# A change to a kernel

A Trainium2 kernel in raw Bass. Each change is traced through the code before it is run; then its result is given, and at the end why.

## The inputs

From the reference program:

~~~python
D_MODEL = 1024
BATCH = 1
SEQ = 512
DEPTH = 2
HEAD_DIM = 64
N_GROUP_HEADS = 4
GROUP_WIDTH = N_GROUP_HEADS * HEAD_DIM
MIX_WIDTH = 4 * GROUP_WIDTH
MLA_Q_RANK = 256
MLA_KV_RANK = 128
MLA_NOPE = 64
MLA_ROPE = 32
MLA_V = 64
SWA_KV_HEADS = 2
SWA_WINDOW = 128
IDX_HEADS = 8
IDX_DIM = 32
DSA_TOPK = 256
FOX_HEADS = 4
D_FF = 4 * D_MODEL
ROPE_THETA = 10000.0
Q_BLOCK = 128
EPS = 1e-6
IN_SPLITS = (
    MLA_Q_RANK, MLA_KV_RANK, MLA_ROPE,
    GROUP_WIDTH, SWA_KV_HEADS * HEAD_DIM, SWA_KV_HEADS * HEAD_DIM,
    GROUP_WIDTH, GROUP_WIDTH, GROUP_WIDTH, IDX_HEADS * IDX_DIM, IDX_DIM, IDX_HEADS,
    GROUP_WIDTH, GROUP_WIDTH, GROUP_WIDTH, FOX_HEADS,
)
IN_WIDTH = sum(IN_SPLITS)
DEPTH_2 = 1
HEADS_PER_GROUP = 8
ATTN_GROUPS = ((128, 1), (512, 4), (2048, 16))
N_GROUPS = len(ATTN_GROUPS)
N_ATTN_HEADS = N_GROUPS * HEADS_PER_GROUP
ATTN_WIDTH = HEADS_PER_GROUP * HEAD_DIM
QKV_WIDTH = N_GROUPS * 3 * ATTN_WIDTH
BLOCK = 128
POOL_WINDOWS = (2, 4, 8, 16)
def setup_inputs(seed=0):
    out = dict(first_inputs(seed))
    for name, value in second_inputs(seed + 1).items():
        if name != "x":
            out[name + "_2"] = value
    return out
def setup_inputs(seed=0):
    import zlib
    import numpy as np
    out = dict(_drawn_inputs(seed))
    spreads = {}
    factors = {'mla_q_norm': 8.0,
     'mla_kv_norm': 6.039,
     'swa_sinks': 8.0,
     'fox_b_f': 2.867,
     'norm_g_2': 3.683,
     'b_ada_2': 8.0,
     'pool_scale_2': 3.308}
    for name, (base, spread) in spreads.items():
        noise = np.random.default_rng([zlib.crc32(name.encode()), seed]).standard_normal(out[name].shape)
        drawn = base * np.exp(spread * noise) if base else spread * noise
        out[name] = __import__('jax').numpy.asarray(drawn.astype(out[name].dtype))
    for name, factor in factors.items():
        out[name] = (out[name] * factor).astype(out[name].dtype)
    return out
~~~

## The kernel

This version passes the check below. Parts that the changes do not touch are left out, as marked.

~~~python
from contextlib import ExitStack
import itertools
import math
import numpy as np
import concourse.bass as bass
from concourse import mybir
F32 = mybir.dt.float32
F32R = mybir.dt.float32r
BF16 = mybir.dt.bfloat16
ALU = mybir.AluOpType
ACT = mybir.ActivationFunctionType
AX = mybir.AxisListType
P = 128
D_MODEL = 1024
SEQ = 512
DEPTH = 2
TT = SEQ // P
KT = D_MODEL // P
# ... lines 19 to 21 left out
HEADS = 4
HD = 64
# ... lines 24 to 27 left out
NEG = -1e30
# ... lines 29 to 39 left out
HALF_K = KT // 2
RAW_SLOTS = 4
SPLIT_SLOTS = 2
JOB_IDX, JOB_A, JOB_B, JOB_C, JOB_D, JOB_V = range(6)
# ... lines 44 to 46 left out
FFN_JOB = OUT_JOB + 2
FFN_GROUPS = 4
GROUP_JOBS = 4
LAYER_JOBS = FFN_JOB + FFN_GROUPS * GROUP_JOBS
LAYER_UNITS = TT * LAYER_JOBS
# ... lines 52 to 55 left out
LAYER_TR = TR_NORM2 + KT
# ... lines 57 to 68 left out
    at, pt = qk_units(0), {}
# ... lines 70 to 79 left out
QK_NO, PT_NO, LAYER_TURNS = number_turns()
# ... lines 81 to 86 left out
SIDE = ([("L",)] + [("U", t) for t in range(TT)] + [("K",)]
# ... lines 88 to 94 left out
    at = {}
# ... lines 96 to 112 left out
def spread(first, end, count):
    return {pos: (pos - first + 1) * count // (end - first) - (pos - first) * count // (end - first)
            for pos in range(first, end)}
HOSTED = {JOB_IDX: {}, JOB_A: {18: 3, 21: 1, 25: 1, 29: 1},
# ... lines 117 to 120 left out
LAYER_SC = NB + NI
LAYER_OV = NI
EARLY_ROUNDS = 2 * ROUNDS
EARLY_STEPS = side_steps(1, NS + 1)
# ... lines 125 to 132 left out
def mask_tables():
    i, j = np.arange(P)[:, None], np.arange(P)[None, :]
    before = np.where(j > i, 0.0, NEG)
# ... lines 136 to 138 left out
B2_GROUPS = (1, 2, 0)
# ... lines 140 to 145 left out
PACK = B2_H * HD + 2 * B2_H
POOL_WINDOWS = (2, 4, 8, 16)
PAD = 16
D_ATTN = B2_H * HD
COL_QKV = 0
COL_Z = 3 * 3 * D_ATTN
COL_U = COL_Z + D_ATTN
COL_ZP = COL_U + 512
# ... lines 154 to 160 stand in the diff
ADA_TILES = KT // FFN_GROUPS
ADA_PARTS = 3 * ADA_TILES
UNIT0 = DEPTH * LAYER_UNITS
# ... lines 164 to 166 left out
SC0 = DEPTH * LAYER_SC
OV0 = DEPTH * LAYER_OV
TOTAL_PIECES = PIECE0 + 2 * (OUT2 + 2)
assert TOTAL_PIECES % RAW_SLOTS == 0
def unit2(job):
    return UNIT0 + TT * job + TT * max(0, job - BRANCH if job < OUT2 else 2)
def piece2(job):
    return PIECE0 + 2 * job
def items2(g):
    if g:
        return [(g, m, 0, 4, 1) for m in range(TT)]
    return [(g, m, 2 * a, 2, 2 if m else 1) for m in range(TT) for a in range(2)]
ITEMS2 = {g: items2(g) for g in B2_GROUPS}
# ... lines 180 to 187 stand in the diff
        step = dil if g < 2 else STRIDE
        for u in range(SKEW):
            n = (2 * P - 1 - u) * step
            if n < 0 or n % dil or n // dil > win // dil:
                hot[NUM_BUCKETS, g, u] = 1.0
                continue
# ... lines 194 to 216 left out
UNITS_CREDIT, PAIR_CREDIT, IDX_CREDIT = TT, 2, 4
# ... lines 218 to 220 left out
        self.eng, self.sem, self.n = eng, sem, 0
    def done(self, ins):
        self.n += 1
        ins.then_inc(self.sem, 1)
        self.eng.wait_ge(self.sem, self.n)
# ... lines 226 to 228 left out
class Room:
    def __init__(self, nc, at):
        self.nc, self.at = nc, at
    def place(self, name, shape, dt=F32):
        t = self.nc.alloc_sbuf_tensor_at(name, shape, dt, offset=self.at)
        self.at += -(-(2 if dt == BF16 else 4) * math.prod(shape[1:]) // 32) * 32
        return t
def build(nc, A, out):
    ctx = ExitStack()
    with ctx:
        def sem(name):
            return ctx.enter_context(nc.semaphore(name))
# ... lines 241 to 249 left out
        X = base.place("X", [P, TT, D_MODEL])
# ... lines 251 to 253 left out
        masks = base.place("masks", [P, 5 * P])
        window, causal, upto = masks[:, 0:2 * P], masks[:, P:2 * P], masks[:, 2 * P:3 * P]
        ones, ident = masks[:, 3 * P:4 * P], masks[:, 4 * P:5 * P]
# ... lines 257 to 271 left out
        room = Room(nc, hT_at)
        h_hi, h_lo = room.place("h_hi", [P, KT, SEQ], F32R), room.place("h_lo", [P, KT, SEQ], F32R)
        free_at = room.at
        room = Room(nc, hT_at)
# ... lines 276 to 279 left out
        room = Room(nc, free_at)
# ... lines 281 to 315 left out
        room = Room(nc, xn_at)
# ... lines 317 to 321 left out
        w_ada = Room(nc, free_at).place("w_ada", [P, ADA_TILES, 3 * D_MODEL])
        room = Room(nc, free_at)
        xn2 = room.place("xn2", [P, TT, D_MODEL])
        room = Room(nc, room.at + 8 * D_MODEL)
# ... lines 326 to 344 stand in the diff
        mod_b, mod = room.place("mod_b", [P, 2 * KT]), room.place("mod", [P, 2 * KT])
        norm_col, pool_gain = room.place("norm_col", [P, KT]), room.place("pool_gain", [P, 4])
        halves = room.place("halves", [P, 2, 2, TT])
        var2, root2, rstd2, newton2 = (room.place(n, [P, 2, TT]) for n in ("var2", "root2", "rstd2", "newton2"))
        inv_count = room.place("inv_count", [P, len(POOL_WINDOWS), PAD])
        head_max, head_neg, head_sum = (
            room.place(n, [P, 3, TT, B2_H]) for n in ("head_max", "head_neg", "head_sum"))
        best, part_a, part_b = (room.place(n, [P, TT, B2_H]) for n in ("best", "part_a", "part_b"))
        G = ctx.enter_context(nc.psum_tensor("G", [P, 4, 512], F32))
        S = ctx.enter_context(nc.psum_tensor("S", [P, 4, 512], F32))
# ... lines 355 to 362 left out
        bank_filled, bank_drained = sem("bank_filled"), sem("bank_drained")
        tr_filled, tr_drained = sem("tr_filled"), sem("tr_drained")
# ... lines 365 to 369 left out
        small_filled, small_drained = sem("small_filled"), sem("small_drained")
        idx_filled, idx_drained = sem("idx_filled"), sem("idx_drained")
        score_filled, score_drained = sem("score_filled"), sem("score_drained")
        o_filled, o_drained = sem("o_filled"), sem("o_drained")
# ... lines 374 to 389 left out
        mod_filled, mod_taken, scaled_ready = sem("mod_filled"), sem("mod_taken"), sem("scaled_ready")
        half_squared, xn2_ready = sem("half_squared"), sem("xn2_ready")
        x_added = sem("x_added")
        x_scaled, hot_loaded, pool_w_loaded = sem("x_scaled"), sem("hot_loaded"), sem("pool_w_loaded")
# ... lines 394 to 405 stand in the diff
                c0 = {Z_JOB: COL_Z, U_JOB: COL_U, ZP_JOB: COL_ZP, GATE_JOBS: COL_GA, GATE_JOBS + 1: COL_GA + 512,
                      GATE_JOBS + 2: COL_GP, GATE_JOBS + 3: COL_GP + 512}[job]
                w, k0 = A["w_in_2"], half * HALF_K
            elif job < OUT2:
                w, c0, k0 = A["w_pool_br_2"] if half else A["w_attn_br_2"], 512 * (job - BRANCH), 0
# ... lines 411 to 416 left out
        def second_params(sp):
            sp.wait_ge(tr_drained, TR0 + PAIR_CREDIT)
# ... lines 419 to 426 left out
            ):
                sp.dma_start(dst, src, allow_slow_non_contiguous=True).then_inc(b2_loaded, 16)
        def second_loads(sp):
            for job in range(OUT2 + 2):
# ... lines 431 to 434 left out
                if job == QKV:
                    sp.wait_ge(xn2_ready, TT)
                    sp.wait_ge(skew_saved, 16)
# ... lines 438 to 458 stand in the diff
            return v.rearrange("p (n w) -> p n w", w=P if g else 2 * P)
        def second_scalar(act, split_high, square_sums, square_roots):
            def ahead(job, half):
                c = 2 * (job + 1) + half
                s = c % RAW_SLOTS
                act.wait_ge(raw_loaded[s], DEPTH * LAYER_LOADS[s] + 16 * (c // RAW_SLOTS + 1))
                if half:
                    act.wait_ge(bank_filled, unit2(job + 1))
                elif BRANCH <= job < OUT2:
                    act.wait_ge(bank_filled, unit2(job) + TT)
# ... lines 469 to 478 stand in the diff
                    act.wait_ge(scaled_ready, TT * half + t + 1)
                    for n, rows in enumerate((xn2, X)):
                        k = 2 * (TT * half + t) + n
                        if k >= 2:
                            act.wait_ge(half_squared, k - 1)
                        act.activation(h_full[:, n, :], rows[:, t, at], ACT.Square,
                                       accum_out=halves[:, half, n, t:t + 1]).then_inc(half_squared, 1)
# ... lines 486 to 488 left out
            for k in range(KT):
                act.wait_ge(tr_filled, TR2_NORM + k + 1)
                if k >= 2:
# ... lines 492 to 537 stand in the diff
                ahead(job, 1)
            for j in range(2):
                at = slice(512 * j, 512 * j + 512)
                for t in range(TT):
                    act.wait_ge(x_added, TT * j + t + 1)
                    act.activation(xn2[:, t, at], X[:, t, at], ACT.Square, accum_out=halves[:, j, 0, t:t + 1]
# ... lines 544 to 547 left out
        def second_vector(dve, step, root, normal_rows):
            def mean_square(t):
# ... lines 550 to 552 left out
                dve.tensor_scalar(var[:, one], sumsq[:, one], 1.0 / D_MODEL, EPS, ALU.mult, ALU.add).then_inc(var_ready, 1)
# ... lines 554 to 579 left out
            for k in range(KT):
                dve.wait_ge(full_ready, k + 1)
                step.done(dve.tensor_copy(h_hi[:, k, :], h_full[:, k % 2, :]))
                dve.tensor_tensor(h_lo[:, k, :], h_full[:, k % 2, :], h_hi[:, k, :].bitcast(F32),
                                  ALU.subtract).then_inc(tr_drained, 1)
            def row_maxima(g, i):
                it = item_base(g) + i
                _, m, tile0, tiles, blocks = ITEMS2[g][i]
                dve.wait_ge(score_filled, SC0 + it + 1)
# ... lines 589 to 595 left out
                ins.then_inc(score_drained, 1)
                dve.wait_ge(score_drained, SC0 + it + 1 + PAIR_CREDIT)
                for e in range(2):
                    heads = slice(2 * tile0 + e, 2 * (tile0 + tiles) + e - 1, 2)
                    ins = dve.tensor_reduce(head_max[:, g, m, heads], own(g, by_tile(g, prob2[:, it % 2, e, :]), blocks),
                                            AX.X, ALU.max)
                step.done(ins)
# ... lines 603 to 624 stand in the diff
            def combine(no, m_a, d_a, m_b, d_b, last):
                step.done(dve.tensor_tensor(best[:], m_a, m_b, ALU.max))
                dve.tensor_tensor(part_a[:], m_a, best[:], ALU.subtract)
                dve.tensor_tensor(part_b[:], m_b, best[:], ALU.subtract).then_inc(combine_max, 1)
                dve.wait_ge(combine_exp, no)
# ... lines 630 to 637 left out
                else:
                    dve.tensor_copy(sum_a[:, :, om], best[:])
                for rows, part in ((sum_a, part_a), (sum_b, part_b)):
                    for t in range(TT):
                        ins = dve.tensor_tensor(heads_of(rows[:, t, ov]), heads_of(rows[:, t, ov]),
# ... lines 643 to 710 stand in the diff
            dve.engine_nop().then_inc(split_ready, 1)
# ... lines 712 to 722 stand in the diff
                    step.done(dve.tensor_tensor(a, a, b, ALU.add))
                    two_parts(h_hi[:, 4 * e + t, :], h_lo[:, 4 * e + t, :], a).then_inc(split_ready, 1)
            for j in range(2):
                for t in range(TT):
                    dve.wait_ge(bank_filled, unit2(OUT2 + j) + t + 1)
                    n, at = t % 2, slice(512 * j, 512 * j + 512)
                    tmp = win[:, n, PAD:]
                    dve.tensor_tensor(tmp, G[:, t, :], gate_row[:, at], ALU.mult).then_inc(bank_drained, 1)
                    dve.wait_ge(bank_drained, unit2(OUT2 + j) + t + 1 + UNITS_CREDIT)
                    dve.tensor_tensor(X[:, t, at], X[:, t, at], tmp, ALU.add).then_inc(x_added, 1)
# ... lines 733 to 740 left out
        def second_tensor(pe, three, product, in_rows, in_columns, turn_rows, turn_unit):
            def all_drained(job):
                pe.wait_ge(bank_drained, unit2(job) + UNITS_CREDIT)
# ... lines 744 to 751 left out
            ins.then_inc(mod_filled, 1)
            pe.wait_ge(tr_drained, TR2_NORM + PAIR_CREDIT)
            pe.wait_ge(mod_ready, 1)
            for t in range(TT):
                pe.wait_ge(xn2_ready, t + 1)
                for k in range(HALF_K):
                    if t == 0 and k == 1:
                        pe.wait_ge(mod_taken, 1)
                    ins = pe.transpose(S[:, k, P * t:P * t + P], xn2[:, t, P * k:P * k + P], ident)
                    if t == TT - 1:
                        ins.then_inc(tr_filled, 1)
            turn_rows(TR2_NORM, lambda k, t: xn2[:, t, P * k:P * k + P], HALF_K, KT)
# ... lines 764 to 840 stand in the diff
                for half, (hi, lo) in enumerate(((at_hi, at_lo), (pt_hi, pt_lo))):
                    pe.wait_ge(low_ready, piece2(BRANCH + e) + half + 1 + RAW_SLOTS)
                    for t in range(TT):
                        unit = unit2(BRANCH + e) + TT * half + t
                        pe.wait_ge(bank_drained, unit + 1)
# ... lines 846 to 848 left out
                        ins.then_inc(bank_filled, 1)
            for j in range(2):
                product(unit2(OUT2 + j), piece2(OUT2 + j), in_rows(h_hi, h_lo), inputs_ready=lambda half:
                        pe.wait_ge(split_ready, 1 + TT * (1 + (half or j))))
# ... lines 853 to 886 left out
        def _(sp):
            def cols(w, l, half, c0, c1, k0=0):
                rows = slice((k0 + half * HALF_K) * P, (k0 + (half + 1) * HALF_K) * P)
# ... lines 890 to 896 left out
            for l in range(DEPTH):
# ... lines 898 to 945 left out
                def group_loads(g):
                    for c in range(2 * GROUP_JOBS):
# ... lines 948 to 957 left out
                        if c == 4 and l == DEPTH - 1:
                            sp.wait_ge(ada_free, g + 1)
                            rows = slice(ADA_TILES * g * P, ADA_TILES * (g + 1) * P)
# ... lines 961 to 972 left out
        def _(pool):
# ... lines 974 to 976 left out
            def split_low(number, c):
                pool.wait_ge(high_ready, number + 1)
                for k in range(0, HALF_K, 2):
                    part = slice(k, k + 2)
# ... lines 981 to 1038 left out
                def ahead(job, half):
                    c = 2 * (job + 1) + half
                    s = c % RAW_SLOTS
                    upto = loads_upto(c) if job + 1 < FFN_JOB else LOADS_TO_GROUPS[s] + 16
                    split_high(c, l * LAYER_LOADS[s] + upto, jobs + (job + 1))
# ... lines 1044 to 1171 left out
                def take_probs(i):
                    width = P * len(key_tiles(i))
                    act.wait_ge(turn_filled, turns + (PT_NO[i, 1] + 1))
                    if i >= 2:
                        act.wait_ge(o_filled, item0 + (i - 1))
                    act.activation(probT[:, i % 2, 1, 0:width], G[:, 1, 0:width], ACT.Copy).then_inc(odd_drained, 1)
# ... lines 1178 to 1468 left out
                def row_maxima(i):
                    width, half = P * len(key_tiles(i)), i % 2
                    dve.wait_ge(score_filled, score0 + (i + 1))
                    dve.tensor_reduce(neg_max[:, half, :], S[:, 2 * half:2 * half + 2, 0:width], AX.X, ALU.max,
                                      negate=True).then_inc(neg_max_ready, 1)
# ... lines 1474 to 1476 left out
                def take_probs(i):
                    width = P * len(key_tiles(i))
                    dve.wait_ge(turn_filled, turns + (PT_NO[i, 0] + 1))
                    if i >= 2:
                        dve.wait_ge(o_filled, item0 + (i - 1))
                    dve.tensor_copy(probT[:, i % 2, 0, 0:width], G[:, 0, 0:width]).then_inc(even_drained, 1)
# ... lines 1483 to 1488 left out
                def take_output(i):
                    p, qt = ITEMS[i]
                    g, hp = PAIRS[p]
                    q = slice(P * qt, P * qt + P)
                    dve.wait_ge(o_filled, item0 + (i + 1))
                    dve.tensor_copy(mixed(g, hp)[:, q], G[:, 2 + i % 2, 0:P]).then_inc(o_drained, 1)
# ... lines 1495 to 1579 left out
            def product(unit, number, operands, n=512, inputs_ready=None, between=None, hosted=None):
                for half in range(2):
                    if inputs_ready:
                        inputs_ready(half)
                    pe.wait_ge(low_ready, number + (half + 1 + RAW_SLOTS))
                    for t in range(TT):
                        if half == 0:
                            pe.wait_ge(bank_drained, unit + (t + 1))
                        for kk in range(HALF_K):
                            ins = three(G[:, t, 0:n], *operands(t, half * HALF_K + kk, half, kk),
                                        half == 0 and kk == 0, half == 1 and kk == HALF_K - 1)
                            if kk == HALF_K - 1:
                                if half:
                                    ins.then_inc(bank_filled, 1)
                                elif t == TT - 1:
                                    ins.then_inc(half_used, 1)
                            if hosted:
                                hosted(16 * half + HALF_K * t + kk)
                    if half == 0 and between:
                        between()
            def in_rows(hi, lo, n=512):
                return lambda t, k, s, kk: (hi[:, k, P * t:P * t + P], lo[:, k, P * t:P * t + P],
                                            w_hi[:, s, kk, 0:n], w_lo[:, s, kk, 0:n])
            def in_columns(hi, lo):
                return lambda t, k, s, kk: (w_hi[:, s, kk, P * t:P * t + P], w_lo[:, s, kk, P * t:P * t + P],
                                            hi[:, k, :], lo[:, k, :])
            def turn_unit(tr, bank, parts):
                pe.wait_ge(tr_drained, tr + 1)
                turn(bank, parts)
# ... lines 1609 to 1803 left out
                def give_probs(i):
                    pe.wait_ge(prob_scaled, item0 + (i + 1))
                    for e in range(2):
                        no = PT_NO[i, e]
                        turn_free(no)
                        for b in range(len(key_tiles(i))):
                            ins = pe.transpose(G[:, no % 2, P * b:P * b + P], prob[:, i % 2, e, P * b:P * b + P], ident)
                        ins.then_inc(turn_filled, 1)
                def values(p, e, kb):
                    g, hp = PAIRS[p]
                    if g == "A":
                        return mla_v[:, kb, HD * (2 * hp + e):HD * (2 * hp + e) + HD]
                    at = HD * (2 * hp + e) + (256 if g == "D" else 0)
                    return rows_v[:, kb, at:at + HD]
                def give_output(i):
                    p = ITEMS[i][0]
                    tiles = key_tiles(i)
                    turns_taken(PT_NO[i, 1])
                    pe.wait_ge(o_drained, item0 + (i + 1))
                    for e, dst in enumerate(output_bank(i)):
                        for b, kb in enumerate(tiles):
                            ins = pe.matmul(dst, values(p, e, kb), probT[:, i % 2, e, P * b:P * b + P],
                                            start=b == 0, stop=b == len(tiles) - 1)
                    ins.then_inc(o_filled, 1)
# ... lines 1828 to 1874 left out
    arrays, ins, outs = {}, {}, []
# ... lines 1876 to 1878 left out
        ins[name] = nc.dram_tensor(f"in_{name}_dram", a.shape, _mybir.dt.from_np(a.dtype), kind="ExternalInput").ap()
    for i, (shape, dtype) in enumerate(_OUTS):
# ... lines 1881 to 1886 left out
~~~

## The check

Each version is built for the chip and then run in the instruction-level simulator with its race detector on. The run must end, and the outputs must be finite and agree with the reference within bounds. A version can fail by a data race, a semaphore race, a deadlock, NaN or inf, wrong values, a read of memory that it has not written, or a refusal by the build. The simulator fills memory that was never written with NaN and refuses most reads of bytes that still belong to an earlier tile.

## Change 1, to the kernel above

~~~diff
--- before.py
+++ after.py
@@ -154,7 +154,7 @@
 COL_GA = COL_ZP + 512
 COL_GP = COL_GA + D_MODEL
 QKV = 0
-Z_JOB, U_JOB, ZP_JOB = 9, 10, 11
+U_JOB, ZP_JOB, Z_JOB = 9, 10, 11
 GATE_JOBS = 12
 BRANCH = 16
 OUT2 = 18
@@ -180,8 +180,15 @@
 def item_base(g):
     return sum(len(ITEMS2[x]) for x in B2_GROUPS[:B2_GROUPS.index(g)])
 TR2_NORM = TR0
-TR2_ATT = TR2_NORM + KT
-TR2_Z = TR2_ATT + 2 * sum(len(x) for x in ITEMS2.values())
+TR2_Z = TR2_NORM + KT
+NI2 = sum(len(x) for x in ITEMS2.values())
+HOSTED2 = {job: {} for job in range(GATE_JOBS)}
+def host_steps(jobs, items, first, end):
+    for pos, count in spread(first, end, 2 * items + 1).items():
+        HOSTED2[jobs[pos // 32]][pos % 32] = count
+host_steps((QKV + 3, QKV + 4), len(ITEMS2[B2_GROUPS[0]]), 2, 62)
+host_steps((QKV + 6, QKV + 7), len(ITEMS2[B2_GROUPS[1]]), 2, 62)
+host_steps((U_JOB, ZP_JOB, Z_JOB), len(ITEMS2[B2_GROUPS[2]]), 2, 94)
 def bucket_tables():
     hot = np.zeros((NUM_BUCKETS + 1, 3, SKEW), np.float32)
     for g, (win, dil) in enumerate(B2_WINDOW):
@@ -326,19 +333,27 @@
         h_full = room.place("h_full", [P, 2, SEQ])
         last_at = room.at
         room = Room(nc, free_at)
-        qkv = room.place("qkv", [P, 16, SEQ])
-        stage_at = room.at
+        qkv = room.place("qkv", [P, 20, SEQ])
+        far_at = room.at
         bias_far = room.place("bias_far", [P, 2, B2_H, P])
+        near_at = room.at
         bias_near = room.place("bias_near", [P, B2_H, 2 * P])
-        prob2, probT2 = room.place("prob2", [P, 2, 2, SEQ]), room.place("probT2", [P, 2, 2, SEQ])
-        sum_a, sum_b = room.place("sum_a", [P, TT, PACK]), room.place("sum_b", [P, TT, PACK])
+        prob2_at = room.at
+        prob2 = room.place("prob2", [P, 2, 2, SEQ])
+        sum_a = room.place("sum_a", [P, TT, PACK])
+        sum_b_at = room.at
+        sum_b = room.place("sum_b", [P, TT, PACK])
         last_at = max(last_at, room.at)
-        room = Room(nc, stage_at)
-        at_hi, at_lo = room.place("at_hi", [P, 4, SEQ], F32R), room.place("at_lo", [P, 4, SEQ], F32R)
-        pt_hi, pt_lo = room.place("pt_hi", [P, 4, SEQ], F32R), room.place("pt_lo", [P, 4, SEQ], F32R)
-        win = room.place("win", [P, 3, PAD + SEQ])
-        pool_w = room.place("pool_w", [P, 4, P])
-        assert room.at <= last_at
+        def again(at, name, dt=F32, shape=(P, 4, SEQ)):
+            return Room(nc, at).place(name, list(shape), dt)
+        block_at = lambda n: free_at + n * 4 * 4 * SEQ
+        pt_hi, pt_lo = again(block_at(0), "pt_hi", F32R), again(block_at(4), "pt_lo", F32R)
+        at_hi, at_lo = again(near_at, "at_hi", F32R), again(prob2_at, "at_lo", F32R)
+        far, sig_zp = again(far_at, "far"), again(prob2_at, "sig_zp")
+        win = again(sum_b_at, "win", F32, (P, 3, PAD + SEQ))
+        pool_w = masks[:, 0:4 * P].rearrange("p (g e) -> p g e", g=4)
+        u_rows, zp_rows, sig_z = qkv[:, 0:4], qkv[:, 16:20], qkv[:, 4:8]
+        gates = [qkv[:, 8:12], qkv[:, 12:16], far, qkv[:, 4:8]]
         assert ada_end <= last_at
         room = Room(nc, last_at)
         gate_row, gain_row = room.place("gate_row", [P, D_MODEL]), room.place("gain_row", [P, D_MODEL])
@@ -394,12 +409,14 @@
         mod_ready, full_ready, neg2_ready, prob2_ready = (
             sem(n) for n in ("mod_ready", "full_ready", "neg2_ready", "prob2_ready"))
         combine_max, combine_exp = sem("combine_max"), sem("combine_exp")
+        even2_filled, odd2_filled, even2_taken, odd2_taken = (
+            sem(n) for n in ("even2_filled", "odd2_filled", "even2_taken", "odd2_taken"))
         pack_ready, pack_saved, pack_loaded = sem("pack_ready"), sem("pack_saved"), sem("pack_loaded")
         z_rows_ready, sigma_ready, pooled_ready = sem("z_rows_ready"), sem("sigma_ready"), sem("pooled_ready")
         split_ready, out_ready, out_saved = sem("split_ready"), sem("out_ready"), sem("out_saved")
         block = ctx.enter_context(nc.Block())
         def weights2(job, half):
-            if job < Z_JOB:
+            if job < U_JOB:
                 g, s = B2_GROUPS[(job - QKV) // 3], (job - QKV) % 3
                 w, c0, k0 = A["w_in_2"], COL_QKV + (3 * g + s) * D_ATTN, half * HALF_K
             elif job < BRANCH:
@@ -438,21 +455,28 @@
                     for g in (1, 2):
                         sp.dma_start(bias_far[:, g - 1], skewed(g * B2_H, B2_H, P, P)).then_inc(bias_loaded, 16)
                     sp.dma_start(bias_near[:], skewed(0, B2_H, 0, 2 * P)).then_inc(bias_loaded, 16)
+                    sp.wait_ge(mod_filled, 1)
+                    sp.dma_start(pool_w, A["pool_w_2"][0].rearrange("g c e -> c g e")).then_inc(pool_w_loaded, 16)
                     sp.wait_ge(x_scaled, 1)
                     sp.dma_start(gain_row[:], A["final_g_2"].unsqueeze(0).broadcast_to([P, D_MODEL])
                                  ).then_inc(gain2_loaded, 16)
-                if job == QKV + 7:
+                if job == ZP_JOB:
                     sp.wait_ge(pack_ready, 1)
                     sp.dma_start(merge_dram.rearrange("(p m) c -> p m c", m=STRIDE), sum_a[:]).then_inc(pack_saved, 16)
                     sp.wait_ge(pack_saved, 16)
                     sp.dma_start(sum_b[:], merge_dram.rearrange("(t p) c -> p t c", p=P)).then_inc(pack_loaded, 16)
-                if job == ZP_JOB:
-                    sp.wait_ge(z_rows_ready, 1)
-                    sp.dma_start(pool_w[:], A["pool_w_2"][0].rearrange("g c e -> c g e")).then_inc(pool_w_loaded, 16)
             for t in range(TT):
                 sp.wait_ge(out_ready, t + 1)
                 sp.dma_start(out[0, P * t:P * t + P, :], X[:, t, :]).then_inc(out_saved, 16)
             sp.wait_ge(out_saved, 16 * TT)
+        def block_of(job):
+            return {QKV + 9: 0, QKV + 10: 4}.get(job, job % 5)
+        def places(g):
+            first = QKV + 3 * B2_GROUPS.index(g)
+            return [qkv[:, 4 * (n % 5):4 * (n % 5) + 4] for n in range(first, first + 3)]
+        def host_order(g):
+            n = len(ITEMS2[g])
+            return [(i - 1 if i else None, i if i < n else None) for i in range(n + 1)]
         def own(g, v, blocks):
             return v[:, :, P:2 * P] if not g and blocks == 1 else v
         def by_tile(g, v):
@@ -469,10 +493,6 @@
                 else:
                     act.wait_ge(half_used, DEPTH * LAYER_JOBS + job + 1 - (2 if job >= OUT2 else 0))
                 act.activation(w_hi[:, c % SPLIT_SLOTS], raw[:, c % RAW_SLOTS], ACT.Copy).then_inc(high_ready, 1)
-            def columns_out(job, place, func=ACT.Copy):
-                for t in range(TT):
-                    act.wait_ge(bank_filled, unit2(job) + t + 1)
-                    act.activation(qkv[:, place + t, :], G[:, t, :], func).then_inc(bank_drained, 1)
             for half in range(2):
                 at = slice(512 * half, 512 * half + 512)
                 for t in range(TT):
@@ -492,46 +512,70 @@
                     act.wait_ge(tr_drained, TR2_NORM + k - 1 + PAIR_CREDIT)
                 act.activation(h_full[:, k % 2, :], S[:, k % 4, :], ACT.Identity, scale=mod[:, KT + k:KT + k + 1],
                                bias=mod[:, k:k + 1]).then_inc(full_ready, 1)
-            for gn, g in enumerate(B2_GROUPS):
-                for s in range(3):
-                    job = QKV + 3 * gn + s
-                    ahead(job, 0)
-                    columns_out(job, 4 * s)
-                    ahead(job, 1)
-                for i, (_, m, tile0, tiles, blocks) in enumerate(ITEMS2[g]):
-                    it = item_base(g) + i
-                    act.wait_ge(neg2_ready, it + 1)
-                    for e in range(2):
-                        part = own(g, by_tile(g, prob2[:, it % 2, e, :]), blocks)
-                        for n in range(tiles):
-                            h = 2 * (tile0 + n) + e
-                            ins = act.activation(part[:, n, :], part[:, n, :], ACT.Exp,
-                                                 bias=head_neg[:, g, m, h:h + 1],
-                                                 accum_out=head_sum[:, g, m, h:h + 1])
-                    ins.then_inc(prob2_ready, 1)
-                if g != B2_GROUPS[0]:
-                    n = gn
-                    act.wait_ge(combine_max, n)
-                    act.activation(part_a[:], part_a[:], ACT.Exp)
-                    act.activation(part_b[:], part_b[:], ACT.Exp).then_inc(combine_exp, 1)
-            def sigmoids(job, place):
-                for t in range(TT):
-                    act.wait_ge(bank_filled, unit2(job) + t + 1)
-                    act.activation(qkv[:, place + t, :], G[:, t, :], ACT.Sigmoid).then_inc(sigma_ready, 1)
-            ahead(Z_JOB, 0)
-            sigmoids(Z_JOB, 0)
-            ahead(Z_JOB, 1)
-            ahead(U_JOB, 0)
-            columns_out(U_JOB, 4)
-            ahead(U_JOB, 1)
-            ahead(ZP_JOB, 0)
-            sigmoids(ZP_JOB, 8)
-            ahead(ZP_JOB, 1)
+            def exponentials2(g, i):
+                it = item_base(g) + i
+                _, m, tile0, tiles, blocks = ITEMS2[g][i]
+                act.wait_ge(neg2_ready, it + 1)
+                for e in range(2):
+                    part = own(g, by_tile(g, prob2[:, it % 2, e, :]), blocks)
+                    for n in range(tiles):
+                        h = 2 * (tile0 + n) + e
+                        ins = act.activation(part[:, n, :], part[:, n, :], ACT.Exp,
+                                             bias=head_neg[:, g, m, h:h + 1],
+                                             accum_out=head_sum[:, g, m, h:h + 1])
+                ins.then_inc(prob2_ready, 1)
+            def take_odd(g, i):
+                it = item_base(g) + i
+                blocks = ITEMS2[g][i][4]
+                act.wait_ge(odd2_filled, it + 1)
+                act.activation(own(g, by_tile(g, prob2[:, it % 2, 1, :]), blocks),
+                               own(g, by_tile(g, S[:, 2 * (it % 2) + 1, :]), blocks), ACT.Copy).then_inc(odd2_taken, 1)
+            def merge_exponentials(no):
+                act.wait_ge(combine_max, no)
+                act.activation(part_a[:], part_a[:], ACT.Exp)
+                act.activation(part_b[:], part_b[:], ACT.Exp).then_inc(combine_exp, 1)
+            def side2():
+                for g in B2_GROUPS:
+                    for before, now in host_order(g):
+                        if before is not None:
+                            take_odd(g, before)
+                        if now is not None:
+                            exponentials2(g, now)
+                        yield
+                        if before is not None:
+                            yield
+            steps2 = side2()
+            put_out = {QKV + 7: len(ITEMS2[B2_GROUPS[0]]), U_JOB: NI2 - len(ITEMS2[0])}
+            def host2(job):
+                dst = far if job == Z_JOB else qkv[:, 4 * block_of(job):4 * block_of(job) + 4]
+                for pos in range(32):
+                    if pos == 15:
+                        ahead(job, 0)
+                    if pos >= 16 and pos % 4 == 3:
+                        t = pos // 4 - TT
+                        if t == 0 and job in put_out:
+                            act.wait_ge(o_drained, OV0 + put_out[job] + PAIR_CREDIT)
+                        act.wait_ge(bank_filled, unit2(job) + t + 1)
+                        act.activation(dst[:, t, :], G[:, t, :], ACT.Copy).then_inc(bank_drained, 1)
+                    for _ in range(HOSTED2[job].get(pos, 0)):
+                        next(steps2)
+                ahead(job, 1)
+            for job in range(GATE_JOBS):
+                host2(job)
+                if job == QKV + 7:
+                    merge_exponentials(1)
+            merge_exponentials(2)
+            act.wait_ge(o_drained, OV0 + NI2 + PAIR_CREDIT)
+            act.wait_ge(bank_drained, unit2(GATE_JOBS) + UNITS_CREDIT)
+            act.activation(sig_zp[:], zp_rows, ACT.Sigmoid).then_inc(sigma_ready, 1)
+            act.activation(sig_z, far[:], ACT.Sigmoid).then_inc(sigma_ready, 1)
             for n in range(4):
                 ahead(GATE_JOBS + n, 0)
-                if n == 1:
-                    act.wait_ge(split_ready, 1)
-                columns_out(GATE_JOBS + n, 4 * n, ACT.Sigmoid)
+                if n == 2:
+                    act.wait_ge(z_rows_ready, 1)
+                for t in range(TT):
+                    act.wait_ge(bank_filled, unit2(GATE_JOBS + n) + t + 1)
+                    act.activation(gates[n][:, t, :], G[:, t, :], ACT.Sigmoid).then_inc(bank_drained, 1)
                 ahead(GATE_JOBS + n, 1)
             for job in range(BRANCH, OUT2 + 1):
                 ahead(job, 0)
@@ -603,22 +647,19 @@
                 heads = slice(2 * tile0, 2 * (tile0 + tiles))
                 dve.tensor_scalar(head_neg[:, g, m, heads], head_max[:, g, m, heads], -1.0, None,
                                   ALU.mult).then_inc(neg2_ready, 1)
-            def take_probs(g, i):
+            def take_even(g, i):
                 it = item_base(g) + i
                 blocks = ITEMS2[g][i][4]
-                if it >= 2:
-                    dve.wait_ge(o_filled, OV0 + it - 1)
-                for e in range(2):
-                    dve.wait_ge(tr_filled, TR2_ATT + 2 * it + e + 1)
-                    dve.tensor_copy(own(g, by_tile(g, probT2[:, it % 2, e, :]), blocks),
-                                    own(g, by_tile(g, G[:, e, :]), blocks)).then_inc(tr_drained, 1)
+                dve.wait_ge(even2_filled, it + 1)
+                dve.tensor_copy(own(g, by_tile(g, prob2[:, it % 2, 0, :]), blocks),
+                                own(g, by_tile(g, S[:, 2 * (it % 2), :]), blocks)).then_inc(even2_taken, 1)
             def take_output(g, i):
                 it = item_base(g) + i
                 _, m, tile0, tiles, _ = ITEMS2[g][i]
                 dve.wait_ge(o_filled, OV0 + it + 1)
                 n = 2 * HD * tiles
                 rows = sum_b if g == 2 else sum_a
-                dve.tensor_copy(rows[:, m, 2 * HD * tile0:2 * HD * tile0 + n], G[:, 2 + it % 2, 0:n]).then_inc(o_drained, 1)
+                dve.tensor_copy(rows[:, m, 2 * HD * tile0:2 * HD * tile0 + n], S[:, 2 * (it % 2), 0:n]).then_inc(o_drained, 1)
             ov, om, od = slice(0, D_ATTN), slice(D_ATTN, D_ATTN + B2_H), slice(D_ATTN + B2_H, PACK)
             def heads_of(v):
                 return v.rearrange("p (h d) -> p h d", h=B2_H)
@@ -643,68 +684,62 @@
                                                 part[:, t, :].unsqueeze(2).broadcast_to([P, B2_H, HD]), ALU.mult)
                 step.done(ins)
                 for t in range(TT):
-                    dst = qkv[:, 12 + t, :] if last else sum_a[:, t, ov]
-                    ins = dve.tensor_tensor(dst, sum_a[:, t, ov], sum_b[:, t, ov], ALU.add)
+                    ins = dve.tensor_tensor(sum_a[:, t, ov], sum_a[:, t, ov], sum_b[:, t, ov], ALU.add)
                 return ins
             for t in range(TT):
                 ins = dve.scalar_tensor_tensor(X[:, t, :], X[:, t, :], rstd2[:, 1, t:t + 1], gain_row[:], ALU.mult, ALU.mult)
             ins.then_inc(x_scaled, 1)
             dve.wait_ge(bias_loaded, 3 * 16)
             for gn, g in enumerate(B2_GROUPS):
-                row_maxima(g, 0)
-                n = len(ITEMS2[g])
-                for i in range(n):
-                    if i + 1 < n:
-                        row_maxima(g, i + 1)
-                    take_probs(g, i)
-                    if i:
-                        if g == 0 and i == 1:
+                for before, now in host_order(g):
+                    if before is not None:
+                        take_even(g, before)
+                    if now is not None:
+                        row_maxima(g, now)
+                    if before is not None:
+                        if g == 0 and before == 0:
                             dve.wait_ge(pack_saved, 16)
-                        take_output(g, i - 1)
-                take_output(g, n - 1)
-                dve.wait_ge(o_drained, OV0 + item_base(g) + n + PAIR_CREDIT)
+                        take_output(g, before)
+                dve.wait_ge(o_drained, OV0 + item_base(g) + len(ITEMS2[g]) + PAIR_CREDIT)
                 if gn == 1:
                     combine(1, head_max[:, 1], head_sum[:, 1], head_max[:, 2], head_sum[:, 2], False
                             ).then_inc(pack_ready, 1)
             dve.wait_ge(pack_loaded, 16)
             step.done(combine(2, head_max[:, 0], head_sum[:, 0], sum_b[:, :, om], sum_b[:, :, od], True))
-            def gated(job, place, first):
-                for t in range(TT):
-                    dve.wait_ge(sigma_ready, first + t + 1)
-                    e = qkv[:, place + t, :]
-                    dve.tensor_tensor(e, e, G[:, t, :], ALU.mult).then_inc(bank_drained, 1)
-                dve.wait_ge(bank_drained, unit2(job + 1) + UNITS_CREDIT)
             def two_parts(hi, lo, src):
                 step.done(dve.tensor_copy(hi, src))
                 return dve.tensor_tensor(lo, src, hi.bitcast(F32), ALU.subtract)
-            gated(Z_JOB, 0, 0)
+            dve.wait_ge(sigma_ready, 2)
             for t in range(TT):
-                ins = dve.tensor_tensor(qkv[:, 12 + t, :], qkv[:, 12 + t, :], qkv[:, t, :], ALU.mult)
+                ins = dve.tensor_tensor(sig_z[:, t, :], sig_z[:, t, :], far[:, t, :], ALU.mult)
+            step.done(ins)
+            for t in range(TT):
+                ins = dve.tensor_tensor(sum_a[:, t, ov], sum_a[:, t, ov], sig_z[:, t, :], ALU.mult)
             ins.then_inc(z_rows_ready, 1)
-            for k in range(4):
-                dve.wait_ge(tr_filled, TR2_Z + k + 1)
-                two_parts(at_hi[:, k, :], at_lo[:, k, :], S[:, 2 + k % 2, :]).then_inc(tr_drained, 1)
+            for t in range(TT):
+                ins = dve.tensor_tensor(zp_rows[:, t, :], zp_rows[:, t, :], sig_zp[:, t, :], ALU.mult)
+            step.done(ins)
             step.done(dve.memset(win[:, :, 0:PAD], 0.0))
-            dve.wait_ge(bank_drained, unit2(U_JOB + 1) + UNITS_CREDIT)
-            dve.wait_ge(tr_drained, TR2_Z + 4 + PAIR_CREDIT)
             for g, w in enumerate(POOL_WINDOWS):
-                u, pooled = qkv[:, 4 + g, :], qkv[:, 12 + g, :]
+                u = u_rows[:, g, :]
                 step.done(dve.tensor_copy(win[:, 0, PAD:], u))
                 at = 0
                 for n in range(g + 1):
                     step.done(dve.tensor_tensor(win[:, 1 + n % 2, PAD:], win[:, at, PAD:],
                                                 win[:, at, PAD - 2 ** n:PAD + SEQ - 2 ** n], ALU.add))
                     at = 1 + n % 2
-                step.done(dve.scalar_tensor_tensor(pooled, win[:, at, PAD:], 1.0 / w, u, ALU.mult, ALU.subtract))
+                step.done(dve.scalar_tensor_tensor(u, win[:, at, PAD:], 1.0 / w, win[:, 0, PAD:], ALU.mult, ALU.subtract))
                 step.done(dve.tensor_tensor(win[:, at, PAD:2 * PAD], win[:, at, PAD:2 * PAD], inv_count[:, g, :], ALU.mult))
-                ins = dve.tensor_tensor(pooled[:, 0:PAD], win[:, at, PAD:2 * PAD], u[:, 0:PAD], ALU.subtract)
+                ins = dve.tensor_tensor(u[:, 0:PAD], win[:, at, PAD:2 * PAD], win[:, 0, PAD:2 * PAD], ALU.subtract)
                 ins.then_inc(pooled_ready, 1)
                 dve.wait_ge(pooled_ready, g + 1)
-            gated(ZP_JOB, 8, TT)
+            for k in range(4):
+                dve.wait_ge(tr_filled, TR2_Z + k + 1)
+                two_parts(at_hi[:, k, :], at_lo[:, k, :], S[:, k, :]).then_inc(tr_drained, 1)
             for g in range(4):
                 dve.wait_ge(small_filled, SM2_POOL + g + 1)
                 full = win[:, g % 2, PAD:]
-                dve.scalar_tensor_tensor(full, S[:, g % 2, :], pool_gain[:, g:g + 1], qkv[:, 8 + g, :], ALU.mult,
+                dve.scalar_tensor_tensor(full, S[:, g % 2, :], pool_gain[:, g:g + 1], zp_rows[:, g, :], ALU.mult,
                                          ALU.mult).then_inc(small_drained, 1)
                 dve.wait_ge(small_drained, SM2_POOL + g + 1 + PAIR_CREDIT)
                 step.done(two_parts(pt_hi[:, g, :], pt_lo[:, g, :], full))
@@ -712,11 +747,11 @@
             dve.wait_ge(bank_drained, unit2(BRANCH) + UNITS_CREDIT)
             for e in range(2):
                 for t in range(TT):
-                    a = qkv[:, 4 * e + t, :]
+                    a = gates[e][:, t, :]
                     dve.wait_ge(bank_filled, unit2(BRANCH + e) + t + 1)
                     dve.tensor_tensor(a, a, G[:, t, :], ALU.mult).then_inc(bank_drained, 1)
                 for t in range(TT):
-                    a, b = qkv[:, 4 * e + t, :], qkv[:, 8 + 4 * e + t, :]
+                    a, b = gates[e][:, t, :], gates[2 + e][:, t, :]
                     dve.wait_ge(bank_filled, unit2(BRANCH + e) + TT + t + 1)
                     dve.tensor_tensor(b, b, G[:, t, :], ALU.mult).then_inc(bank_drained, 1)
                     dve.wait_ge(bank_drained, unit2(BRANCH + e) + TT + t + 1 + UNITS_CREDIT)
@@ -764,77 +799,89 @@
             def give_scores(g, i):
                 it = item_base(g) + i
                 _, m, tile0, tiles, blocks = ITEMS2[g][i]
-                pe.wait_ge(score_drained, SC0 + it + 1)
+                if it >= 2:
+                    pe.wait_ge(o_drained, OV0 + it - 1 + PAIR_CREDIT)
                 q = slice(m, None, STRIDE) if g else slice(P * m, P * m + P)
                 k = q if g else slice(P * (m + 1 - blocks), P * m + P)
+                queries, keys, _ = places(g)
                 for n in range(tiles):
                     for e in range(2):
                         at = slice(HD * e, HD * e + HD)
                         dst = own(g, by_tile(g, S[:, 2 * (it % 2) + e, :]), blocks)[:, n, :]
-                        ins = pe.matmul(dst, qkv[at, tile0 + n, q], qkv[at, 4 + tile0 + n, k], start=True, stop=True)
+                        ins = pe.matmul(dst, queries[at, tile0 + n, q], keys[at, tile0 + n, k], start=True, stop=True)
                 ins.then_inc(score_filled, 1)
             def give_probs(g, i):
                 it = item_base(g) + i
                 blocks = ITEMS2[g][i][4]
                 pe.wait_ge(prob2_ready, it + 1)
-                for e in range(2):
-                    pe.wait_ge(tr_drained, TR2_ATT + 2 * it + e + 1)
+                for e, filled in enumerate((even2_filled, odd2_filled)):
                     for b in range(4):
                         if not g and blocks == 1 and b % 2 == 0:
                             continue
-                        ins = pe.transpose(G[:, e, P * b:P * b + P], prob2[:, it % 2, e, P * b:P * b + P], ident)
-                    ins.then_inc(tr_filled, 1)
+                        ins = pe.transpose(S[:, 2 * (it % 2) + e, P * b:P * b + P], prob2[:, it % 2, e, P * b:P * b + P], ident)
+                    ins.then_inc(filled, 1)
             def give_output(g, i):
                 it = item_base(g) + i
                 _, m, tile0, tiles, blocks = ITEMS2[g][i]
-                pe.wait_ge(tr_drained, TR2_ATT + 2 * it + 2 + PAIR_CREDIT)
-                pe.wait_ge(o_drained, OV0 + it + 1)
+                pe.wait_ge(even2_taken, it + 1)
+                pe.wait_ge(odd2_taken, it + 1)
+                values = places(g)[2]
                 for n in range(tiles):
                     for e in range(2):
                         h = 2 * (tile0 + n) + e
-                        dst = G[:, 2 + it % 2, HD * (2 * n + e):HD * (2 * n + e) + HD]
+                        dst = S[:, 2 * (it % 2), HD * (2 * n + e):HD * (2 * n + e) + HD]
                         for b in range(blocks):
                             place = n if g else 2 * n + 2 - blocks + b
-                            ins = pe.matmul(dst, probT2[:, it % 2, e, P * place:P * place + P],
-                                            qkv[:, 8 + m + 1 - blocks + b, HD * h:HD * h + HD],
+                            ins = pe.matmul(dst, prob2[:, it % 2, e, P * place:P * place + P],
+                                            values[:, m + 1 - blocks + b, HD * h:HD * h + HD],
                                             start=b == 0, stop=b == blocks - 1)
                 ins.then_inc(o_filled, 1)
+            def side2():
+                for gn, g in enumerate(B2_GROUPS):
+                    all_drained(QKV + 3 * gn + 3)
+                    for before, now in host_order(g):
+                        if before is not None:
+                            give_probs(g, before)
+                        if now is not None:
+                            give_scores(g, now)
+                        yield
+                        if before is not None:
+                            give_output(g, before)
+                            yield
+            steps2 = side2()
+            def host2(job):
+                def step2(pos):
+                    for _ in range(HOSTED2[job].get(pos, 0)):
+                        next(steps2)
+                return step2
             for gn, g in enumerate(B2_GROUPS):
-                all_drained(QKV + 3 * gn)
                 for s in range(3):
                     job = QKV + 3 * gn + s
                     rows = every_fourth(h_hi, h_lo) if g else in_rows(h_hi, h_lo)
                     ready = (lambda half: pe.wait_ge(tr_drained, TR2_NORM + HALF_K * (half + 1) + PAIR_CREDIT)) if job == QKV else None
-                    product(unit2(job), piece2(job), rows if s == 2 else in_columns(h_hi, h_lo), inputs_ready=ready)
-                all_drained(QKV + 3 * gn + 3)
-                n = len(ITEMS2[g])
-                give_scores(g, 0)
-                for i in range(n):
-                    if i + 1 < n:
-                        give_scores(g, i + 1)
-                    give_probs(g, i)
-                    if i:
-                        give_output(g, i - 1)
-                give_output(g, n - 1)
-                pe.wait_ge(o_drained, OV0 + item_base(g) + n + PAIR_CREDIT)
-            pe.wait_ge(score_drained, SC0 + len(ITEMS2[1]) + len(ITEMS2[2]) + len(ITEMS2[0]) + PAIR_CREDIT)
-            product(unit2(Z_JOB), piece2(Z_JOB), in_rows(h_hi, h_lo))
-            all_drained(U_JOB)
-            product(unit2(U_JOB), piece2(U_JOB), in_columns(h_hi, h_lo))
-            pe.wait_ge(z_rows_ready, 1)
-            for k in range(4):
-                turn_unit(TR2_Z + k, S[:, 2 + k % 2, :], lambda t: qkv[:, 12 + t, P * k:P * k + P])
-            all_drained(ZP_JOB)
-            product(unit2(ZP_JOB), piece2(ZP_JOB), in_columns(h_hi, h_lo))
-            for n in range(4):
-                product(unit2(GATE_JOBS + n), piece2(GATE_JOBS + n), in_columns(h_hi, h_lo))
-                if n:
-                    continue
-                pe.wait_ge(pool_w_loaded, 16)
-                for g in range(4):
+                    product(unit2(job), piece2(job), rows if s == 2 else in_columns(h_hi, h_lo), inputs_ready=ready,
+                            hosted=host2(job))
+            for job in (U_JOB, ZP_JOB, Z_JOB):
+                product(unit2(job), piece2(job), in_rows(h_hi, h_lo) if job == Z_JOB else in_columns(h_hi, h_lo),
+                        hosted=host2(job))
+            def mixing(pos):
+                if pos % 3 == 1 and pos // 3 < 4:
+                    k = pos // 3
+                    if k == 0:
+                        pe.wait_ge(o_drained, OV0 + NI2 + PAIR_CREDIT)
+                        pe.wait_ge(z_rows_ready, 1)
+                    turn_unit(TR2_Z + k, S[:, k, :], lambda t: sum_a[:, t, P * k:P * k + P])
+                if pos >= 17 and pos % 3 == 2 and pos < 29:
+                    g = pos // 3 - 5
+                    if g == 0:
+                        pe.wait_ge(pool_w_loaded, 16)
+                        pe.wait_ge(tr_drained, TR2_Z + 2 + PAIR_CREDIT)
                     pe.wait_ge(pooled_ready, g + 1)
                     pe.wait_ge(small_drained, SM2_POOL + g + 1)
-                    pe.matmul(S[:, g % 2, :], pool_w[:, g, :], qkv[:, 12 + g, :], start=True, stop=True).then_inc(small_filled, 1)
+                    pe.matmul(S[:, g % 2, :], pool_w[:, g, :], u_rows[:, g, :], start=True, stop=True).then_inc(small_filled, 1)
+            for n in range(4):
+                product(unit2(GATE_JOBS + n), piece2(GATE_JOBS + n), in_columns(h_hi, h_lo),
+                        hosted=mixing if n == 2 else None)
             all_drained(BRANCH)
             pe.wait_ge(split_ready, 1)
             for e in range(2):
~~~

### Trace

1. Hunks in order.
 - Jobs renumbered: U=9, ZP=10, Z=11. `TR2_ATT` goes; `HOSTED2` spreads attention steps over product positions.
 - SBUF: `qkv` grows to 20 tiles and `probT2` goes. `pt_*`, `at_*`, `far`, `sig_zp`, `win` and `pool_w` become overlays.
 - Four semaphores `even2_*`/`odd2_*` are added.
 - SP: `pool_w` is loaded early, behind `mod_filled`; the pack moves to ZP.
 - ScalarE: attention is hosted and all drains become Copy, with sigmoids later.
 - VectorE: `take_even`, output from S, pooling in place.
 - TensorE: scores, transposes and outputs share S banks 2*(it%2) and +1; `mixing` runs inside gate 2.

2. Space. Old: 32768 + 8192 + 8192 + 16384 + 16896 = 82432 bytes from `free_at`. New: 40960 (`qkv`) + 8192 + 8192 + 8192 (`prob2`) + 8448 + 8448 = 82432. `last_at` does not move. `at_hi` (8192) fits bias_near, `at_lo` and `sig_zp` fit prob2, and `win` is 3*528*4 = 6336 within sum_b's 8448. Blocks 0 and 4 at byte offsets 0 and 32768 are exactly qkv[0:4] and qkv[16:20].

3. Step counts. Items are 4, 4 and 8, so `2 * items + 1` gives 9, 9 and 17. TensorE's `side2` yields once for i=0 and twice for each of i=1..n, which is 2n+1; ScalarE's yields the same with an empty second step. `spread` hands out exactly that number over positions 2..61 or 2..93. No `next` runs out and no step is left over.

4. Do the S banks collide? Item 0 scores into banks 0 and 1, item 1 into 2 and 3.
 - Transposes of item 0 go back into 0 and 1 after `prob2_ready`, which follows VectorE's read of the scores through `neg2_ready`.
 - `take_even` reads bank 0 after `even2_filled`; TensorE is then at most in bank 1.
 - `give_output` writes bank 0 after `even2_taken` and `odd2_taken`.
 - Scores of item 2 wait for `OV0 + it - 1 + PAIR_CREDIT`, that is one output taken with credit 2 added: item 0. Item 15 waits for 14 outputs, items 0..13.
 The dropped `score_drained` waits are covered by this chain. The products accumulate in G only, and the PSUM page keeps accumulation groups in different banks apart.

5. Does reusing `prob2` for the transposes lose data? `take_even` overwrites prob2[it%2, 0] after the even transposes have read it, `take_odd` likewise. `row_maxima(it+2)` writes the slot after `score_filled`, behind the `o_drained` of `it`, so `give_output(it)` has finished. For group 0 with one block, transposes, copies and `place = 2n+1` all use only odd blocks, so no unwritten column is read. Closed.

6. Deadlock between hosts? Iteration (0,1): TensorE runs probs 0, scores 1, output 0. ScalarE: `take_odd(0)`, `exponentials2(1)`. VectorE: `take_even(0)`, `row_maxima(1)`, `take_output(0)`. Iteration (1,2): scores 2 need `take_output(0)`, which VectorE did before `row_maxima(2)`. The last iteration has no scores.
 In a product, `half_used` comes at position 15 before `hosted(15)`, and ScalarE runs `ahead(job, 0)` before its step 15. Bank t fills at 19+4t before TensorE's hosted step; ScalarE drains there before its own step. Both sides meet waits in the same order, so no cycle appears.

7. Pack. `take_output` of group 0 item 0 waits `pack_saved`, and scores of item 2 (about position 23 of job 9) wait for it in turn. SP saves at job 10's iteration after `pack_ready`, from `combine(1)`. That needs group 2, hosted in jobs 6 and 7, and `merge_exponentials(1)` after host2(7). Could SP be held short of job 10 by raw slots? Job 10's pieces 20 and 21 reuse slots 0 and 1 of pieces 16 and 17, whose high halves are split in `ahead(7, ...)`, before job 8. SP's exact release wait is in omitted lines; the printed dependences give no cycle.

8. Are qkv blocks overwritten early? Jobs 0..8 go to blocks 0,1,2,3,4,0,1,2,3.
 - Job 5 writes block 0, group 1's queries: ScalarE passed `odd2_filled` of item 3 in job 4, after all of group 1's scores. Job 6 on block 1 closes likewise.
 - Job 7 writes block 2, group 1's values: `put_out` waits 4 outputs.
 - Job 8 on block 3 follows group 2's scores, U on block 0 (group 2's values) waits 8 outputs, and ZP on block 4 follows group 2's scores.
 - Z goes to `far`, over bias_far, last read for group 2, behind the same wait of 8.
 Readers: `all_drained(QKV + 3 * gn + 3)` covers queries, keys and values.

9. Late overlays.
 - ScalarE waits all 16 outputs before writing `sig_zp` over prob2 and `sig_z` over block 1 (group 0's queries). Gates 0 and 1 take blocks 2 and 3 after that.
 - Gates 2 and 3 overwrite `far` and `sig_z`, behind `z_rows_ready`, which follows VectorE's reads of both.
 - `at_lo` takes prob2 after the zp product has read `sig_zp` with `step.done`.
 - `at_hi` covers bias_near, read earlier by the same engine, which waits on `score_drained` after each item's reads.
 - `win` covers sum_b after combine 2.

10. Pooling in place. `win[:, 0]` keeps u, and sums go to windows 1 and 2, so subtracting `win[:, 0, PAD:]` equals the old subtraction, first 16 columns included. `pt_hi[g]` overwrites u_rows[g] after `small_filled` says the matmul read it; `pt_lo[g]` overwrites zp_rows[g] after `small_drained`, when `full` is made.

11. `mixing`. Transposes at positions 1, 4, 7, 10 into banks 0..3; pool matmuls at 17, 20, 23, 26 into banks 0 and 1, behind `TR2_Z + 2 + PAIR_CREDIT`. For k=2, `turn_unit` needs k=0 drained; VectorE reaches that after pooling, which depends on `sigma_ready` 2 and no gate product. ScalarE issues the sigmoids before the gates. No cycle. Z now uses silu as `sig_z * far` by token rows, matching sum_a's rows; ZP is in columns, matching the pool output.

12. Riskiest: `pool_w` over masks[0:512], which includes `ones`. SP waits `xn2_ready` TT, `skew_saved` and `mod_filled` first, so layers, skew table and modulation matmul are past. `ident` at 512:640 survives. Whether an omitted line reads `ones` later cannot be seen; no printed later line does.

13. Engines: S and G are touched only by TensorE, VectorE and ScalarE. The pool-weight DMA writes SBUF. `bank_drained` changes hands from ScalarE to VectorE only behind `unit2(BRANCH) + UNITS_CREDIT`, so its increments stay ordered.

14. No fault follows from the printed lines. The riskiest accesses are the shared S banks, closed by `pe.wait_ge(o_drained, OV0 + it - 1 + PAIR_CREDIT)`, and pool_w over the masks, closed by `sp.wait_ge(mod_filled, 1)` as far as lines are printed. The forecast is a pass.

Verdict before the run: it passes the check (chance of passing: 82 in 100).

### Result

The version passed the check. It also gave the right result on a Trainium2 chip.

## Why change 1 passed

A near version failed with a data race:

~~~text
RaceCondition: Single-core race (core 0)
READ(far_142) without proper synchronization with prior op WRITE(far_142) which is Activation instruction #831, but this READ is only synchronized with Activation instructions through #830.
Prior Instruction I-2545 : ACT Activation wait:S[bank_filled]>=239 out=[dt.float32@far_142_set+1024:[[2048, 128], [1, 512]]] in=[dt.float32@G_set+1024:[[2048, 128], [1, 512]], 0, 1, 0] func=ActivationFunctionType.Copy  update:S[bank_drained]++1
[cut]
~~~

From that version to this one:

~~~diff
--- before.py
+++ after.py
@@ -567,4 +567,5 @@
             merge_exponentials(2)
             act.wait_ge(o_drained, OV0 + NI2 + PAIR_CREDIT)
+            act.wait_ge(bank_drained, unit2(GATE_JOBS) + UNITS_CREDIT)
             act.activation(sig_zp[:], zp_rows, ACT.Sigmoid).then_inc(sigma_ready, 1)
             act.activation(sig_z, far[:], ACT.Sigmoid).then_inc(sigma_ready, 1)
~~~

The change lets ScalarE read its own recent writes. `host2(Z_JOB)` copies G into `far`, and soon after `act.activation(sig_z, far[:], ACT.Sigmoid)` reads `far` on the same engine. Program order does not make that read safe. The line that does is `act.wait_ge(bank_drained, unit2(GATE_JOBS) + UNITS_CREDIT)`.

The near version differs only by lacking that line. Its message names an Activation write of `far_142` at offset 1024, which is tile 2, fed from G's bank 2. It waits for `bank_filled` 239: unit2(11) + 2 + 1, so unit2(11) is 236. The reader is not printed, but `far` is a name that this change adds, so its readers can be found from the diff. They are the sigmoid over `far[:]`, the second activation after the place of the missing wait, and VectorE, which comes behind the `sigma_ready` that this sigmoid itself increments. A VectorE read would thus be synchronized past #831, so the reader is the sigmoid.

With unit2(12) = 240, the wait asks for 240 plus the credit: all four Z copies have incremented `bank_drained`.

The rule that a read needs synchronization with its own engine's prior write comes from the message. The VectorE page agrees for consecutive ops: it reports a same-engine read-after-write stale without a semaphore, including a ScalarE accumulator output used as the next op's `scale`. Here other activations stand between the copy and the sigmoid. This exact pair on a chip without the wait: not run.

The trace in hindsight. The forecast was right, but the trace missed the deciding place. Step 9 orders the sigmoids only by "waits all 16 outputs"; it never asks whether ScalarE's own copies into `far` had landed, and no step quotes the added `bank_drained` wait.

Two steps have false words. Step 1 says of ScalarE that "all drains become Copy": the drains of jobs 0 to 11 do, but the four gate jobs are still drained with `ACT.Sigmoid` into `gates[n]`. Step 4: "TensorE is then at most in bank 1". After `even2_filled` for item 0, TensorE can finish bank 1 and go on to item 1's scores in banks 2 and 3, since `give_probs` is followed by `give_scores` with no wait on `even2_taken`. Bank 0 stays free, so the conclusion holds.

Steps 7 and 12 leaned on left-out lines (SP's slot waits, later readers of `ones`); the pass raised no fault there.

To carry over. When a change makes an engine read back a buffer that the same engine wrote shortly before, look for a wait on the semaphore those writes increment, and check that its value covers the last write.
